# A change to a kernel

A Trainium2 kernel in raw Bass. Each change is traced through the code before it is run; then its result is given, and at the end why.

## The inputs

From the reference program:

~~~python
D_MODEL = 1024
BATCH = 1
SEQ = 256
DEPTH = 1
CHUNK = 64
P_DIM = 256
SB_HEAD_DIM = 64
SB_WIDTH = 3 * D_MODEL // 8
SB_HEADS = SB_WIDTH // SB_HEAD_DIM
SB_QBLOCK = 128
ML_HEADS = 4
ML_WIDTH = 3 * D_MODEL // 8
ML_HEAD_DIM = ML_WIDTH // ML_HEADS
CONV_K = 4
SGU_WIDTH = D_MODEL - SB_WIDTH - ML_WIDTH
SGU_GROUPS = 4
SGU_GROUP_DIM = SGU_WIDTH // SGU_GROUPS
SGU_BLOCK = 128
IN_SPLITS = (SB_WIDTH, SB_WIDTH, SB_WIDTH, ML_WIDTH, ML_WIDTH, ML_WIDTH, ML_WIDTH, ML_HEADS, ML_HEADS, SGU_WIDTH, SGU_WIDTH)
N_IN = 3 * SB_WIDTH + 4 * ML_WIDTH + 2 * ML_HEADS + 2 * SGU_WIDTH
N_GROUPS = 4
EXPERTS_PER_GROUP = 8
N_EXPERTS = N_GROUPS * EXPERTS_PER_GROUP
TOP_K = 2
D_EXPERT = D_MODEL // 4
MOE_BLOCK = 512
EPS = 1e-6
F32 = jnp.float32
CONV_WIDTH = D_MODEL
CONV_TAPS = 31
DIFF_HEADS = 8
DIFF_HEAD_DIM = 64
DIFF_V_DIM = 2 * DIFF_HEAD_DIM
QK_WIDTH = DIFF_HEADS * 2 * DIFF_HEAD_DIM
ATTN_WIDTH = DIFF_HEADS * DIFF_V_DIM
ROPE_THETA = 500000.0
Q_BLOCK = 128
TOP_K_2 = 8
def setup_inputs(seed=0):
    out = dict(first_inputs(seed))
    for name, value in second_inputs(seed + 1).items():
        if name != "x":
            out[name + "_2"] = value
    return out
def setup_inputs(seed=0):
    import zlib
    import numpy as np
    out = dict(_drawn_inputs(seed))
    spreads = {}
    factors = {'conv_b': 3.664,
     'igate_b': 46.644,
     'sgu_ln_b': 3.869,
     'router_gb': 3.415,
     'router_eb': 2.961,
     'ple_norm_g': 2.904,
     'norm1_g_2': 2.667,
     'conv_dw_b_2': 4.176,
     'conv_ln_g_2': 3.118,
     'conv_ln_b_2': 7.364,
     'b_pw2_2': 5.397,
     'q_norm_g_2': 4.268,
     'k_norm_g_2': 5.502,
     'lambda_q1_2': 124.96,
     'lambda_k1_2': 124.312,
     'lambda_q2_2': 7.469,
     'lambda_k2_2': 4.346,
     'subln_g_2': 2.757}
    for name, (base, spread) in spreads.items():
        noise = np.random.default_rng([zlib.crc32(name.encode()), seed]).standard_normal(out[name].shape)
        drawn = base * np.exp(spread * noise) if base else spread * noise
        out[name] = __import__('jax').numpy.asarray(drawn.astype(out[name].dtype))
    for name, factor in factors.items():
        out[name] = (out[name] * factor).astype(out[name].dtype)
    return out
~~~

## The kernel

This version passes the check below. Parts that the changes do not touch are left out, as marked.

~~~python
import contextlib
import math
import numpy as np
import concourse.bass as bass
from concourse import mybir
F32 = mybir.dt.float32
I32 = mybir.dt.int32
BF16 = mybir.dt.bfloat16
F32R = mybir.dt.float32r
ALU = mybir.AluOpType
ACT = mybir.ActivationFunctionType
AX = mybir.AxisListType
P = 128
T = 256
TT = T // P
D = 1024
KC = D // P
# ... lines 18 to 25 left out
AH, AD = 8, 64
# ... lines 27 to 34 left out
JOB = 32
PER = 4
JOBS = 80
# ... lines 38 to 61 left out
def moe_sp_first(sp, m, ev, first, last):
    for e in range(first, last):
# ... lines 64 to 103 left out
def part_out(act, m, ev, part):
    for t in range(TT):
# ... lines 106 to 108 left out
        act.copy(m.tok3[:, part * TT + t, :].rearrange("q (k p) -> q k p", k=KC),
# ... lines 110 to 130 left out
def moe_act(act, m, ev, ps):
    def rows_out(at, r):
        act.wait_ge(ev(m.p + "T"), at)
        act.copy(m.xsT[:, 4 * r:4 * r + 4, :].rearrange("p a b -> p (a b)"), ps[:, BT, :]).then_inc(ev(m.p + "Te"), 1)
# ... lines 135 to 147 left out
def moe_dve(dve, m, ev, ps):
    def onehot(g):
        first = [dve.value_load(m.lst[0:1, bass.ds(g + (4 + h) * JOBS, 1)], min_val=0, max_val=2 * T - JOB) for h in range(2)]
        for j in range(PER):
            e = dve.value_load(m.lst[0:1, bass.ds(g + j * JOBS, 1)], min_val=0, max_val=m.E - 1)
            dve.tensor_tensor(m.oneh[:, :, JOB * j:JOB * j + JOB],
                              m.iota[:, bass.ds(first[j // 2], JOB)].unsqueeze(1).to_broadcast([P, TT, JOB]),
                              m.pos[:, :, bass.ds(e, 1)].to_broadcast([P, TT, JOB]), ALU.is_equal)
            dve.tensor_copy(m.tgs[:, :, 1 + j:2 + j], m.gate[:, :, bass.ds(e, 1)])
# ... lines 157 to 171 left out
    def one(g):
        dve.wait_ge(ev(m.p + "silu"), g + 1)
        dve.tensor_tensor(m.hid, m.sg, ps[:, BG, 256:512], ALU.mult).then_inc(ev(m.p + "hid"), 1)
        dve.wait_ge(ev(m.p + "hT"), g + 1)
# ... lines 176 to 179 left out
        dve.tensor_scalar(m.S, m.iota[:, T:2 * T], m.sc[:, 0:1], None, ALU.is_equal).then_inc(ev(m.p + "S"), 1)
# ... lines 181 to 192 left out
def moe_pe(pe, m, ev, ps):
# ... lines 194 to 229 left out
    def one(g, i, which, first):
# ... lines 231 to 233 left out
        if first:
# ... lines 235 to 251 left out
        last.then_inc(ev(m.p + "hT"), 1)
# ... lines 253 to 255 left out
        if first:
# ... lines 257 to 265 left out
    for i in range(m.NQ):
        g = window_end(pe, m, i - 1) if i else 0
        one(g, i, (0, 1, 2, 3), True)
        for h, which in enumerate(((0, 1, 0, 1), (2, 3, 2, 3))):
# ... lines 270 to 291 left out
        last = pe.matmul(ps[0:E, BT, 0:1], m.mask[:, t, :], m.ones[:, 0:1], start=(t == 0), stop=(t == TT - 1))
# ... lines 293 to 298 left out
        last = pe.transpose(ps[0:1, BT, i * JOBS:(i + 1) * JOBS], m.job[0:JOBS, i:i + 1], m.ident[0:JOBS, 0:JOBS])
    last.then_inc(ev(m.p + "jobrows"), 1)
def route_lists_dve(dve, m, ev, ps):
# ... lines 302 to 314 left out
    dve.tensor_reduce(m.rank[0:E, :], m.more[0:E, :], AX.X, ALU.add)
# ... lines 316 to 358 left out
    dve.tensor_reduce(m.abcd, m.picked, AX.X, ALU.add)
# ... lines 360 to 377 left out
def build_program(nc, A, out):
    ctx = contextlib.ExitStack()
    with ctx:
# ... lines 381 to 383 left out
        def ev(name):
            if name not in sems:
                sems[name] = nc.alloc_semaphore(name=name)
            return sems[name]
# ... lines 388 to 397 left out
        hT = big[:, TT * D:TT * D + KC * T].rearrange("p (k t) -> p k t", k=KC)
# ... lines 399 to 427 left out
        ps = ctx.enter_context(nc.psum_tensor("ps", [P, 8, 512], F32))
# ... lines 429 to 466 left out
        def moe_buffers(prefix, E, most):
# ... lines 468 to 480 left out
            m.gate = take("gate", [P, TT, E])
# ... lines 482 to 520 left out
        def load_gu1(eng, slot, e, sem):
            for j, w in enumerate((A["w_gate"], A["w_up"])):
# ... lines 523 to 530 left out
        qT = mc("qT", [P, AH, T])
        kT = mc("kT", [P, AH, T])
        v_tm = mc("v_tm", [P, TT, D])
        gc = mc("gc", [P, TT, D])
        pbuf = mc("pbuf", [P, 2, 2, 3 * P])
# ... lines 536 to 541 left out
        st2 = mc("st2", [P, 128])
        rot = mc("rot", [P, 2, TT, 8])
        lnm = mc("lnm", [P, T])
        qk_sq = qT.rearrange("p a b -> p (a b)").rearrange("p (t d) -> p t d", t=TT)
        gc_c = gc.rearrange("p t d -> p (t d)").rearrange("p (c t) -> p c t", c=KC)
        aT = mc("aT", [P, 3 * P])
        q_tm, k_tm, o_tm = kT.rearrange("p a b -> p (a b)").rearrange("p (t d) -> p t d", t=TT), hn_tm, hn_tm
        ga = uT.rearrange("p a b -> p (a b)")[:, 0:TT * D].rearrange("p (t d) -> p t d", t=TT)
# ... lines 550 to 582 left out
        loads = []
        def slot_view(slot, k, n):
            return ring[:, slot, 0:k * n].rearrange("p (k n) -> p k n", k=k)
        def add_load(src, k, n, by, value):
            nonlocal n_loads
            slot = n_loads % RING
            slot_total[slot] += 16
            loads.append(dict(dst=slot_view(slot, k, n), src=src, slot=slot, free=slot_user[slot], here=slot_total[slot]))
            slot_user[slot] = (by, value)
            n_loads += 1
            return len(loads) - 1
        down_total = [0] * DOWN_SLOTS
        def add_moe(m):
            m.before = slot_user[:]
            m.gu_total, m.down_total = slot_total[:], down_total[:]
            base = n_loads % RING
            m.gu_slot = lambda at: (base + at % GU_SLOTS) % RING if at % GU_SLOTS < RING else RING
            for e in range(m.E):
                slot_total[m.gu_slot(e)] += m.gu_inc
                down_total[e % DOWN_SLOTS] += 16
            for slot in range(RING):
                slot_user[slot] = (m.p + "acc", 1)
        L_IN = [add_load(colblock(w_in, c * 384, 384), KC, 384, "proj", n)
                for c, n in enumerate((5, 8, 10, 14, 18, 20, 22))]
        L_IN.append(add_load(colblock(w_in, 2696, 512), KC, 512, "proj", 24))
        L_ADA = [add_load(colblock(A["w_ada_2"][0], n * 512, 512), KC, 512, "ada_part", n + 1) for n in range(12)]
        L_OUT = [add_load(colblock(A["w_out"][0], n * 512, 512), KC, 512, "o_proj", 2 * n + 2) for n in range(2)]
        N_MIX = len(loads)
        add_moe(m1)
        L_PLE = [add_load(colblock(A["ple_gate_w"][0], n * 512, 512), KC, 512, "ple_g", 2 * n + 2) for n in range(2)]
        L_PROJ = add_load(A["ple_proj_w"][0].rearrange("(k p) n -> p k n", p=P), 2, D, "ple_p", 4)
        w_in2 = A["w_in_2"][0]
        def cols2(c, by, value):
# ... lines 616 to 622 stand in the diff
        L_SD = add_load(A["w_sh_down_2"][0].rearrange("(k p) n -> p k n", p=P), 2, D, "sh_d", 1)
        add_moe(m2)
        NUM = (7, 3)
        def load(sp, i):
            x = loads[i]
            if x["free"]:
                sp.wait_ge(ev(x["free"][0]), x["free"][1])
            sp.dma_start(x["dst"], x["src"]).then_inc(ev(f"w_in{x['slot']}"), 16)
        def norm(act, ready, name):
            act.preload_act_table(ACT.Ln)
            if ready:
                act.wait_ge(ev(ready), 1)
            for t in range(TT):
                act.activation(parts[:, t, :], x_tm[:, t, :], ACT.Square, accum_out=stat[:, t:t + 1])
            act.drain()
            act.activation(stat[:, 2:4], stat[:, 0:2], ACT.Ln, scale=1.0 / D, bias=EPSC)
            act.drain()
            act.activation(stat[:, 4:6], stat[:, 2:4], ACT.Exp, scale=-0.5).then_inc(ev(name), 1)
        def chunks_out(act, name, done, gain=None):
            for c in range(KC):
                act.wait_ge(ev(name), c // 2 + 1)
                kw = {} if gain is None else dict(scale=cols[:, gain + c:gain + c + 1])
                act.activation(hT[:, c, :], ps[:, 4 + c // 2, (c % 2) * T:(c % 2 + 1) * T], ACT.Copy, **kw)
            act.drain().then_inc(ev(done), 1)
        def scale_rows(dve, name, gain=None, out=hn_tm):
            dve.wait_ge(ev(name), 1)
            for t in range(TT):
                if gain is None:
                    dve.tensor_scalar(out[:, t, :], x_tm[:, t, :], stat[:, 4 + t:5 + t], None, ALU.mult)
                else:
                    dve.scalar_tensor_tensor(out[:, t, :], x_tm[:, t, :], stat[:, 4 + t:5 + t], gain, ALU.mult,
                                             ALU.mult)
        def arrived(pe, i):
            pe.wait_ge(ev(f"w_in{loads[i]['slot']}"), loads[i]["here"])
        def transposes(pe, src, bank0, name):
            for c in range(KC):
                for t in range(TT):
                    last = pe.transpose(ps[:, bank0 + c // 2, (c % 2) * T + t * P:(c % 2) * T + (t + 1) * P],
                                        src[:, t, c * P:(c + 1) * P], ident[:])
                if c % 2:
                    last.then_inc(ev(name), 1)
        with nc.Block() as first:
            @first.sync
            def _(sp):
# ... lines 667 to 669 left out
                def rowdma(dst, src):
                    sp.dma_start(dst, src).then_inc(ev("rows_in"), 16)
# ... lines 672 to 705 left out
            @first.gpsimd
# ... lines 707 to 766 left out
            @first.scalar
            def _(act):
# ... lines 769 to 777 left out
                act.copy(cols[:], ps[:, 7, 0:N_ROWS])
                act.copy(cols96[:], ps[0:MLD, 7, 64:104])
                act.drain().then_inc(ev("cols_ready"), 1)
                for c in range(KC):
                    act.wait_ge(ev("h_T"), c // 2 + 1)
                    act.activation(hT[:, c, :], ps[:, c // 2, (c % 2) * T:(c % 2 + 1) * T], ACT.Copy,
# ... lines 784 to 787 left out
                def take(dst, view, func=ACT.Copy, **kw):
                    nonlocal g
                    act.wait_ge(ev("proj"), g + 1)
                    act.activation(dst, view(ps[:, g % 4, :]), func, **kw).then_inc(ev("proj_evac"), 1)
# ... lines 792 to 821 left out
                def ada(n):
# ... lines 823 to 825 left out
                    act.copy(adap[:], ps[:, 2, :]).then_inc(ev("ada_row"), 1)
# ... lines 827 to 850 left out
                act.copy(gcol, ps[:, 2, 0:16].rearrange("p (t c) -> p t c", t=TT))
# ... lines 852 to 871 left out
                for c in range(KC):
                    act.wait_ge(ev("y_T"), c // 2 + 1)
                    act.activation(hT[:, c, :], ps[:, 4 + c // 2, (c % 2) * T:(c % 2 + 1) * T], ACT.Copy,
# ... lines 875 to 891 left out
                act.copy(pT.rearrange("p a b -> p (a b)"), ps[:, 0, :]).then_inc(ev("pT_ready"), 1)
# ... lines 893 to 898 left out
            @first.vector
            def _(dve):
# ... lines 901 to 908 left out
                dve.reciprocal(stat[:, 16:24], stat[:, 16:24])
# ... lines 910 to 966 left out
                dve.tensor_reduce(mean, v4, AX.X, ALU.add)
# ... lines 968 to 974 left out
                dve.tensor_reduce(var, sq, AX.X, ALU.add).then_inc(ev("sgu_var"), 1)
# ... lines 976 to 993 left out
                def sumsq(dst, src, junk, shape3):
                    dve.tensor_tensor(junk, src, src, ALU.mult)
                    dve.drain()
                    return dve.tensor_reduce(dst, junk, AX.X, ALU.add)
# ... lines 998 to 1033 left out
                dve.reciprocal(stat[:, 40:48], stat[:, 40:48])
# ... lines 1035 to 1042 left out
                for t in range(TT):
                    dve.tensor_reduce(stat[:, 24 + 4 * t:28 + 4 * t],
                                      scratch[:, t, 0:MLW].rearrange("p (h d) -> p h d", h=MLH), AX.X, ALU.add)
# ... lines 1046 to 1101 left out
                dve.tensor_tensor(m1.gate, er, m1.mask, ALU.mult)
                dve.drain()
                dve.tensor_reduce(stat[:, 18:20], m1.gate, AX.X, ALU.add)
# ... lines 1105 to 1107 left out
                dve.reciprocal(stat[:, 18:20], stat[:, 18:20])
                dve.drain()
                for t in range(TT):
                    dve.tensor_scalar(m1.gate[:, t, :], m1.gate[:, t, :], stat[:, 18 + t:19 + t], None, ALU.mult)
# ... lines 1112 to 1133 left out
            @first.tensor
            def _(pe):
# ... lines 1136 to 1153 left out
                for j in range(2):
                    group(MLH, T, lambda k: gate_w[:, k, j * MLH:(j + 1) * MLH], lambda k: hT[:, k, :])
                for i, (kind, m) in enumerate([("T", P), ("T", P), ("tok", 0), ("T", MLD), ("T", MLD), ("tok", 0), ("tok", 0),
                                               ("tok", 0)]):
                    w = loads[L_IN[i]]["dst"]
                    arrived(pe, L_IN[i])
                    if kind == "T":
                        for c in range(384 // m):
                            last = group(m, T, lambda k: w[:, k, c * m:(c + 1) * m], lambda k: hT[:, k, :])
                    else:
                        n = w.shape[2]
                        for t in range(TT):
                            last = group(P, n, lambda k: hT[:, k, t * P:(t + 1) * P], lambda k: w[:, k, :])
# ... lines 1167 to 1169 left out
                def ada(n):
                    w = loads[L_ADA[n]]["dst"]
                    arrived(pe, L_ADA[n])
# ... lines 1173 to 1217 left out
                for t in range(TT):
                    for j, r in enumerate((3, 6)):
# ... lines 1220 to 1272 left out
                for n in range(2):
                    w = loads[L_OUT[n]]["dst"]
                    arrived(pe, L_OUT[n])
                    for t in range(TT):
                        for k in range(KC):
                            last = pe.matmul(ps[:, 2 * n + t, :], hT[:, k, t * P:(t + 1) * P], w[:, k, :],
# ... lines 1279 to 1284 left out
                for t in range(TT):
                    for k in range(KC):
                        last = pe.matmul(ps[:, 4 + t, 0:36], hT[:, k, t * P:(t + 1) * P], rw[:, k, :], start=(k == 0),
                                         stop=(k == KC - 1))
                    last.then_inc(ev("router"), 1)
                for b in range(4):
                    pe.matmul(ps[:, b, :], zero[:], hn_tm[:, 0, 0:512], start=True, stop=True)
                route_lists_pe(pe, m1, ev, ps)
                moe_pe(pe, m1, ev, ps)
                pe.wait_ge(ev("hn3_ready"), 1)
                pe.wait_ge(ev("p_in"), 16)
                for c in range(2):
                    for t in range(TT):
                        last = pe.transpose(ps[:, 0, c * T + t * P:c * T + (t + 1) * P], p_tm[:, t, c * P:(c + 1) * P], ident[:])
                last.then_inc(ev("p_T"), 1)
                transposes(pe, hn_tm, 4, "h3_T")
                pe.wait_ge(ev("h3T_ready"), 1)
                pe.wait_ge(ev("pT_ready"), 1)
                for n in range(2):
                    arrived(pe, L_PLE[n])
                    w = loads[L_PLE[n]]["dst"]
                    for t in range(TT):
                        for k in range(KC):
                            last = pe.matmul(ps[:, 4 + 2 * n + t, :], hT[:, k, t * P:(t + 1) * P], w[:, k, :], start=(k == 0),
                                             stop=(k == KC - 1))
                        last.then_inc(ev("ple_g"), 1)
                arrived(pe, L_PROJ)
                w = loads[L_PROJ]["dst"]
                for n in range(2):
                    for t in range(TT):
                        for k in range(2):
                            last = pe.matmul(ps[:, 2 * n + t, :], pT[:, k, t * P:(t + 1) * P], w[:, k, n * 512:(n + 1) * 512],
                                             start=(k == 0), stop=(k == 1))
# ... lines 1318 to 1323 stand in the diff
                def small(dst, src, name="c2_in"):
                    sp.dma_start(dst, src).then_inc(ev(name), 16)
                def vec(v, n=D):
                    return v.to_broadcast([P, n])
                small(bcn[:, 0:D], vec(A["norm1_g_2"]), "n3_in")
                small(bcn[:, D:2 * D], vec(mod[:, D:2 * D]), "n3_in")
                small(bcs, vec(mod[:, 0:D]), "n3_in")
                dw = A["conv_dw_2"][0].rearrange("k (c p) -> (k c) p", p=P)
                for j in range(2):
                    small(drows[:, j, :], dw[124 * j:124 * j + 124, :])
                for j, nm in enumerate(("conv_dw_b_2", "conv_ln_g_2", "conv_ln_b_2")):
                    small(crows[KC * j:KC * j + KC, :], A[nm][0].rearrange("(c p) -> c p", p=P))
                small(qg[:, 0, :], vec(A["q_norm_g_2"], AD))
                small(qg[:, 1, :], vec(A["k_norm_g_2"], AD))
                small(subg, vec(A["subln_g_2"], 2 * AD))
                for j, nm in enumerate(("lambda_q1_2", "lambda_k1_2", "lambda_q2_2", "lambda_k2_2")):
                    small(lqk[:, j, :], vec(A[nm], AD))
                for t in range(TT):
                    small(posi[:, t:t + 1], A["positions_2"][0, t * P:(t + 1) * P].rearrange("(p a) -> p a", a=1))
                for i in (L_A + L_QKV)[RING:]:
                    load(sp, i)
                for i in L_G:
                    load(sp, i)
                sp.wait_ge(ev("at_s"), AH)
                sp.dma_start(bcu[:, 0, :], vec(A["b_pw2_2"])).then_inc(ev("bcu_in"), 16)
                sp.dma_start(bcu[:, 1, :], vec(mod[:, 2 * D:3 * D])).then_inc(ev("bcu_in"), 16)
                for i in L_PW + L_O2 + [L_SGU, L_SD]:
                    load(sp, i)
                moe_sp_first(sp, m2, ev, 0, 2)
                sp.wait_ge(ev("h5_ready"), 1)
                small(bc2[:, 0, :], vec(A["norm2_g_2"]), "n4_in")
                small(bc2[:, 1, :], vec(mod[:, 4 * D:5 * D]), "n4_in")
                small(bc2[:, 2, :], vec(mod[:, 3 * D:4 * D]), "n4_in")
                small(rw2, A["w_router_2"][0].rearrange("(k p) n -> p k n", p=P), "rw2_in")
                small(rb2, vec(A["router_bias_2"], 64), "rw2_in")
                sp.wait_ge(ev("h6_ready"), 1)
                sp.dma_start(g2row[:], vec(mod[:, 5 * D:6 * D])).then_inc(ev("g2_in"), 16)
                moe_sp_first(sp, m2, ev, 2, PER)
                moe_sp(sp, m2, ev)
                for t in range(TT):
                    for n in range(2):
                        sp.wait_ge(ev("out_ready"), 2 * t + n + 1)
                        sp.dma_start(out[0].rearrange("(t p) d -> p t d", p=P)[:, t, n * 512:(n + 1) * 512],
                                     out_tm[:, t, n * 512:(n + 1) * 512]).then_inc(ev("stored"), 16)
                sp.wait_ge(ev("stored"), 64)
            @second.gpsimd
            def _(pool):
                pool.memset(uT[:, :, 0:UPAD], 0.0)
                pool.memset(cmask, 0.0)
                for j in range(ROT):
                    pool.memset(invf[:, j:j + 1], float(np.float32(THETA) ** np.float32(-j / ROT)))
                pool.drain()
                blk = cmask.rearrange("p (a c) -> p a c", a=3)[:, 0:3:2, :]
                pool.affine_select(out=blk, in_=blk, compare_op=ALU.is_ge, fill=-1e30, base=0,
                                   pattern=[[0, 2], [-1, P]], channel_multiplier=1)
                pool.drain().then_inc(ev("c2_consts"), 1)
                pool.wait_ge(ev("h6_ready"), 1)
# ... lines 1381 to 1386 stand in the diff
                act.copy(cc, ps[:, 0, 256:280])
                act.drain().then_inc(ev("dw_ready"), 1)
                chunks_out(act, "h5_T", "h5T_ready")
                for c in range(KC):
                    act.wait_ge(ev("u_proj"), 2 * c + 2)
                    act.activation(gc_c[:, c, :], ps[:, 2 * (c % 2) + 1, 0:T], ACT.Sigmoid)
                    act.copy(uT[:, c, UPAD:], ps[:, 2 * (c % 2), 0:T])
                    act.drain().then_inc(ev("u_out"), 1)
                for g in range(12):
                    act.wait_ge(ev("qkv"), g + 1)
                    dst = (q_tm, k_tm, v_tm)[g // 4]
                    act.copy(dst[:, g % 2, (g % 4) // 2 * 512:(g % 4) // 2 * 512 + 512], ps[:, 4 + g % 4, :]).then_inc(
                        ev("qkv_out"), 1)
                    if g == 3:
                        act.drain()
                        act.activation(qk_sq, q_tm, ACT.Square).then_inc(ev("qk_sq"), 1)
                act.drain()
                act.wait_ge(ev("ang"), 1)
                act.activation(rot.rearrange("p a t j -> p (a t j)"), rot.rearrange("p a t j -> p (a t j)"),
                               ACT.Sin).then_inc(ev("rot_ready"), 1)
                act.wait_ge(ev("lam_dot"), 1)
                act.activation(st2[:, 64:66], st2[:, 64:66], ACT.Exp).then_inc(ev("lam_exp"), 1)
                for j in range(2):
                    s32 = st2[:, 32 * j:32 * j + 32]
                    act.preload_act_table(ACT.Ln)
                    act.wait_ge(ev("qk_ss"), j + 1)
                    if j == 0:
                        act.activation(qk_sq, k_tm[:], ACT.Square).then_inc(ev("qk_sq"), 1)
# ... lines 1415 to 1425 stand in the diff
                        for t, (a, b) in enumerate(((0, P), (P, 3 * P))):
                            v = pbuf[:, h % 2, mp, a:b]
                            j = 4 * (h % 2) + 2 * mp + t
# ... lines 1429 to 1439 stand in the diff
                for h in range(AH):
# ... lines 1441 to 1451 stand in the diff
                        act.wait_ge(ev("c_norm"), 1)
                        for c in range(KC):
                            act.activation(convT[:, c, :], convT[:, c, :], ACT.Silu, scale=cc[:, KC + c:KC + c + 1],
                                           bias=cc[:, 2 * KC + c:2 * KC + c + 1])
                        act.drain().then_inc(ev("s_ready"), 1)
                act.wait_ge(ev("o_ss"), 1)
                act.activation(st2[:, 0:16], st2[:, 0:16], ACT.Ln, scale=1.0 / (2 * AD), bias=EPSC)
                act.drain()
                act.activation(st2[:, 0:16], st2[:, 0:16], ACT.Exp, scale=-0.5).then_inc(ev("o_rstd"), 1)
                for gt in (ga, gc):
                    act.activation(gt, gt, ACT.Sigmoid).then_inc(ev("gates_sig"), 1)
                chunks_out(act, "y2_T", "y2T_ready")
                norm(act, "h5_ready", "rstd6")
                chunks_out(act, "h6_T", "h6T_ready")
                part_out(act, m2, ev, 0)
                for t in range(TT):
                    act.wait_ge(ev("router2"), t + 1)
                    act.activation(scr[:, t, :], ps[:, t, 0:64], ACT.Sigmoid).then_inc(ev("scores"), 1)
                part_out(act, m2, ev, 1)
                for k in range(2):
                    act.wait_ge(ev("sh_gu"), k + 1)
                    act.activation(shs[:, k, :], ps[:, 4 + k, 0:T], ACT.Silu).then_inc(ev("sh_silu"), 1)
                part_out(act, m2, ev, 2)
                moe_act(act, m2, ev, ps)
            @second.vector
            def _(dve):
                def modulated(name, bc, sc, sh):
                    dve.scalar_tensor_tensor(sc, sc, 1.0, bc, ALU.add, ALU.mult)
                    dve.drain()
                    scale_rows(dve, name, sc)
                    dve.drain()
                    for t in range(TT):
# ... lines 1484 to 1489 left out
                posf = st2[:, 66:68]
# ... lines 1491 to 1495 left out
                turns = st2[:, 96:112].rearrange("p (t j) -> p t j", t=TT)
# ... lines 1497 to 1515 left out
                lp = st2[:, 64:66]
                for j in range(2):
                    dve.tensor_tensor(lqk[:, 2 * j, :], lqk[:, 2 * j, :], lqk[:, 2 * j + 1, :], ALU.mult)
                    dve.drain()
                    dve.tensor_reduce(lp[:, j:j + 1], lqk[:, 2 * j, :], AX.X, ALU.add)
                dve.tensor_scalar(subg, subg, 1.0 - LAMBDA0, None, ALU.mult)
                dve.drain().then_inc(ev("lam_dot"), 1)
                def conv(*chunks):
                    dve.wait_ge(ev("u_out"), chunks[-1] + 1)
# ... lines 1525 to 1535 left out
                def qk_norm(j, x):
                    dve.wait_ge(ev("qkv_out"), 4 * j + 4)
                    xs = x[:].rearrange("p t (g d) -> p (t g) d", d=AD)
                    s32 = st2[:, 32 * j:32 * j + 32]
                    dve.wait_ge(ev("qk_sq"), j + 1)
                    dve.tensor_reduce(s32, qk_sq.rearrange("p t (g d) -> p (t g) d", d=AD), AX.X, ALU.add).then_inc(
# ... lines 1542 to 1548 left out
                    g4 = gc.rearrange("p t (r g j) -> p t r g j", g=16, j=ROT)
                    for t in range(TT):
# ... lines 1551 to 1553 left out
                        for r, (a, b) in enumerate(((x1, cos), (x2, sin), (x2, cos), (x1, sin))):
                            dve.tensor_tensor(g4[:, t, r], a, b, ALU.mult)
                        dve.drain()
                        dve.tensor_tensor(x1, g4[:, t, 0], g4[:, t, 1], ALU.subtract)
                        dve.tensor_tensor(x2, g4[:, t, 2], g4[:, t, 3], ALU.add)
                    dve.drain().then_inc(ev("k2_ready" if j else "q2_ready"), 1)
                dve.wait_ge(ev("dw_ready"), 1)
                conv(0, 1)
                conv(2, 3)
                conv(4, 5)
                conv(6, 7)
                dve.drain().then_inc(ev("conv2"), 1)
                qk_norm(0, q_tm)
                qk_norm(1, k_tm)
                dve.wait_ge(ev("lam_exp"), 1)
                nlam = st2[:, 68:69]
                dve.tensor_tensor(nlam, lp[:, 1:2], lp[:, 0:1], ALU.subtract)
                dve.drain()
                dve.tensor_scalar(nlam, nlam, -LAMBDA0, None, ALU.add)
                dve.drain()
                def maxima(h):
                    dve.wait_ge(ev("at_s"), h + 1)
                    for mp in range(2):
                        for t, (a, b) in enumerate(((0, P), (P, 3 * P))):
                            j = 4 * (h % 2) + 2 * mp + t
                            dve.tensor_tensor_reduce(out=pbuf[:, h % 2, mp, a:b], in0=ps[:, 4 + 2 * (h % 2) + mp, a:b],
                                                     in1=cmask[:, a:b], scale=1.0, scalar=-3e38, op0=ALU.add, op1=ALU.max,
                                                     accum_out=st2[:, 72 + j:73 + j])
                    j = 72 + 4 * (h % 2)
                    dve.drain()
                    dve.tensor_scalar(st2[:, j:j + 4], st2[:, j:j + 4], -AD ** -0.5, None, ALU.mult).then_inc(ev("at_max"), 1)
                maxima(0)
                dve.wait_ge(ev("c_sum"), 1)
                dve.tensor_scalar(lnm, ps[:, 0, 0:T], 1.0 / D, None, ALU.mult)
# ... lines 1588 to 1624 stand in the diff
                dve.wait_ge(ev("o_rstd"), 1)
                dve.tensor_tensor(of, of, st2[:, 0:16].unsqueeze(2).to_broadcast([P, 16, 2 * AD]), ALU.mult)
                dve.drain()
                dve.tensor_tensor(of, of, subg.unsqueeze(1).to_broadcast([P, 16, 2 * AD]), ALU.mult)
                dve.wait_ge(ev("gates_sig"), 1)
                dve.drain()
                dve.tensor_tensor(of, of, gf, ALU.mult)
                dve.wait_ge(ev("gates_sig"), 2)
                dve.wait_ge(ev("bcu_in"), 32)
                for n in range(2):
                    for t in range(TT):
                        half = slice(n * 512, (n + 1) * 512)
                        tmp = v_tm[:, t, half]
                        dve.wait_ge(ev("pw"), 2 * n + t + 1)
                        dve.tensor_tensor(tmp, ps[:, 2 * n + t, :], bcu[:, 0, half], ALU.add)
                        dve.drain()
                        dve.tensor_tensor(tmp, tmp, gc[:, t, half], ALU.mult)
                        dve.drain()
                        dve.tensor_tensor(gc[:, t, half], tmp, o_tm[:, t, half], ALU.add)
                dve.drain().then_inc(ev("y2_ready"), 1)
                for n in range(2):
                    for t in range(TT):
                        half = slice(n * 512, (n + 1) * 512)
                        dve.wait_ge(ev("o2"), 2 * n + t + 1)
                        dve.tensor_tensor(v_tm[:, t, half], ps[:, 2 * n + t, :], bcu[:, 1, half], ALU.mult)
                        dve.drain()
                        dve.tensor_tensor(x_tm[:, t, half], x_tm[:, t, half], v_tm[:, t, half], ALU.add)
                dve.drain().then_inc(ev("h5_ready"), 1)
                dve.wait_ge(ev("n4_in"), 48)
                modulated("rstd6", bc2[:, 0, :], bc2[:, 1, :], bc2[:, 2, :])
                dve.drain().then_inc(ev("h6_ready"), 1)
                dve.wait_ge(ev("rw2_in"), 32)
# ... lines 1657 to 1691 left out
                dve.tensor_tensor(m2.gate, scr, m2.mask, ALU.mult)
                dve.drain()
                dve.tensor_reduce(stat[:, 18:20], m2.gate, AX.X, ALU.add)
                dve.drain()
                dve.reciprocal(stat[:, 18:20], stat[:, 18:20])
                dve.drain()
                for t in range(TT):
                    dve.tensor_scalar(m2.gate[:, t, :], m2.gate[:, t, :], stat[:, 18 + t:19 + t], ROUTED_SCALE, ALU.mult, ALU.mult)
# ... lines 1700 to 1713 left out
                        dve.tensor_tensor(out_tm[:, t, half], out_tm[:, t, half], x_tm[:, t, half], ALU.add).then_inc(
                            ev("out_ready"), 1)
            @second.tensor
            def _(pe):
                def product(bank, lhs, rhs, name=None, kk=KC, start=True):
                    for k in range(kk):
                        last = pe.matmul(bank, lhs(k), rhs(k), start=(k == 0 and start), stop=(k == kk - 1))
                    if name:
                        last.then_inc(ev(name), 1)
                def tok_tile(t):
                    return lambda k: hT[:, k, t * P:(t + 1) * P]
                pe.wait_ge(ev("c2_in"), 16 * 14)
                for j in range(2):
                    pe.transpose(ps[:, 0, 124 * j:124 * j + 124], drows[:, j, :], ident[0:124, 0:124])
                pe.transpose(ps[:, 0, 256:280], crows, ident[0:3 * KC, 0:3 * KC]).then_inc(ev("dw_T"), 1)
                pe.wait_ge(ev("hn5_ready"), 1)
                transposes(pe, hn_tm, 4, "h5_T")
                pe.wait_ge(ev("h5T_ready"), 1)
                for c in range(KC):
                    a, b = loads[L_A[2 * (c // 4)]], loads[L_A[2 * (c // 4) + 1]]
                    if c % 4 == 0:
                        arrived(pe, L_A[2 * (c // 4)])
                        arrived(pe, L_A[2 * (c // 4) + 1])
                    if c >= 2:
                        pe.wait_ge(ev("u_out"), c - 1)
                    for j, w in enumerate((a["dst"], b["dst"])):
                        product(ps[:, 2 * (c % 2) + j, 0:T], lambda k: w[:, k, (c % 4) * P:(c % 4 + 1) * P],
                                lambda k: hT[:, k, :], "u_proj")
                for g in range(12):
                    if g % 2 == 0:
                        arrived(pe, L_QKV[g // 2])
                    if g >= 4:
# ... lines 1746 to 1757 stand in the diff
                        pe.wait_ge(ev("at_max"), h - 1)
                    for mp in range(2):
                        b, bank = AD * mp, ps[:, 4 + 2 * (h % 2) + mp, :]
                        q, k = qT[b:b + AD, h, :], kT[b:b + AD, h, :]
# ... lines 1762 to 1797 stand in the diff
                for n in range(2):
                    arrived(pe, L_PW[n])
                    w = loads[L_PW[n]]["dst"]
                    for t in range(TT):
                        product(ps[:, 2 * n + t, :], lambda k: convT[:, k, t * P:(t + 1) * P], lambda k: w[:, k, :], "pw")
                pe.wait_ge(ev("y2_ready"), 1)
                transposes(pe, gc, 4, "y2_T")
                pe.wait_ge(ev("y2T_ready"), 1)
                for n in range(2):
                    arrived(pe, L_O2[n])
                    w = loads[L_O2[n]]["dst"]
                    for t in range(TT):
                        product(ps[:, 2 * n + t, :], tok_tile(t), lambda k: w[:, k, :], "o2")
                pe.wait_ge(ev("h6_ready"), 1)
                transposes(pe, hn_tm, 4, "h6_T")
                pe.wait_ge(ev("h6T_ready"), 1)
                pe.wait_ge(ev("rw2_in"), 32)
                for t in range(TT):
                    product(ps[:, t, 0:64], tok_tile(t), lambda k: rw2[:, k, :], "router2")
                arrived(pe, L_SGU)
                w = loads[L_SGU]["dst"]
                for j in range(4):
                    product(ps[:, 4 + j, 0:T], lambda k: w[:, k, j * P:(j + 1) * P], lambda k: hT[:, k, :], "sh_gu")
                pe.wait_ge(ev("sh_hid"), 1)
                pe.wait_ge(ev("scores"), 2)
                arrived(pe, L_SD)
                w = loads[L_SD]["dst"]
                for t in range(TT):
                    for n in range(2):
                        product(ps[:, 2 * t + n, :], lambda k: shT[:, k, t * P:(t + 1) * P],
                                lambda k: w[:, k, n * 512:(n + 1) * 512], kk=2)
                pe.drain().then_inc(ev("sh_d"), 1)
# ... lines 1830 to 1855 left out
~~~

## The check

Each version is built for the chip and then run in the instruction-level simulator with its race detector on. The run must end, and the outputs must be finite and agree with the reference within bounds. A version can fail by a data race, a semaphore race, a deadlock, NaN or inf, wrong values, a read of memory that it has not written, or a refusal by the build. The simulator fills memory that was never written with NaN and refuses most reads of bytes that still belong to an earlier tile. The race detector takes semaphore waits and drains, with what follows from them, as order. Queue order serves between TensorE's matmuls and transposes, except in the row-tile case below; on another engine it does not order a compute instruction's write after an earlier compute instruction's read, whatever the distance. It also counts as data races, when nothing orders them, two engines on one PSUM bank and 32-partition quadrant, reads included; two matmuls from different row tiles of one tiling mode into one bank and quadrant; and two Pool instructions in which different Q7 cores both read or both write the same 16 partitions, the cores being counted from each operand's start partition. A wait on an engine's compute instruction covers its earlier compute instructions. Most reads of SBUF or PSUM bytes last written under another tensor's name are refused, padding included.

## Change 1, to the kernel above

~~~diff
--- before.py
+++ after.py
@@ -616,7 +616,7 @@
             return add_load(colblock(w_in2, 512 * c, 512), KC, 512, by, value)
         L_A = [cols2(c, "u_proj", v) for c, v in ((0, 8), (2, 8), (1, 16), (3, 16))]
         L_QKV = [cols2(4 + c, "qkv", 2 * c + 2) for c in range(6)]
-        L_G = [cols2(10 + c, "gates2", 2 * c + 2) for c in range(4)]
+        L_G = [cols2(10 + (c + 2) % 4, "gates2", 2 * c + 2) for c in range(4)]
         L_PW = [add_load(colblock(A["w_pw2_2"][0], n * 512, 512), KC, 512, "pw", 2 * n + 2) for n in range(2)]
         L_O2 = [add_load(colblock(A["w_out_2"][0], n * 512, 512), KC, 512, "o2", 2 * n + 2) for n in range(2)]
         L_SGU = add_load(colblock(A["w_sh_gu_2"][0], 0, 512), KC, 512, "sh_gu", 4)
@@ -1318,6 +1318,8 @@
                         last.then_inc(ev("ple_p"), 1)
         renew()
         nc.all_engine_barrier()
+        def gate_bank(g):
+            return (2, 3, 0, 2, 0, 1, 0, 1)[g]
         with nc.Block() as second:
             @second.sync
             def _(sp):
@@ -1381,6 +1383,11 @@
                 moe_pool(pool, m2, ev)
             @second.scalar
             def _(act):
+                def gate_out(g):
+                    act.wait_ge(ev("gates2"), g + 1)
+                    dst = (ga, gc)[g // 4]
+                    act.copy(dst[:, g % 2, (g % 4) // 2 * 512:(g % 4) // 2 * 512 + 512], ps[:, gate_bank(g), :]).then_inc(
+                        ev("gates2_out"), 1)
                 norm(act, None, "rstd5")
                 act.wait_ge(ev("dw_T"), 1)
                 act.copy(dwc.rearrange("p c k -> p k c"), ps[:, 0, 0:248].rearrange("p (k c) -> p k c", c=KC))
@@ -1415,11 +1422,17 @@
                     act.activation(s32, s32, ACT.Ln, scale=1.0 / AD, bias=EPSC)
                     act.drain()
                     act.activation(s32, s32, ACT.Exp, scale=-0.5).then_inc(ev("qk_rstd"), 1)
+                    if j == 0:
+                        act.wait_ge(ev("conv2"), 1)
+                        gate_out(0)
+                        gate_out(1)
                 for j, dst in enumerate((qT, kT)):
                     for c in range(KC):
                         act.wait_ge(ev("qk_T"), 4 * j + c // 2 + 1)
                         act.copy(dst[:, c, :], ps[:, 4 + c // 2, (c % 2) * T:(c % 2 + 1) * T])
                     act.drain().then_inc(ev("qkT_ready"), 1)
+                    if j == 0:
+                        gate_out(2)
                 def weights(h):
                     act.wait_ge(ev("at_max"), h + 1)
                     for mp in range(2):
@@ -1429,11 +1442,6 @@
                             act.activation(v, v, ACT.Exp, scale=AD ** -0.5, bias=st2[:, 72 + j:73 + j],
                                            accum_out=st2[:, 80 + j:81 + j])
                     act.drain().then_inc(ev("at_p"), 1)
-                def gate_out(g):
-                    act.wait_ge(ev("gates2"), g + 1)
-                    dst = (gc, ga)[g // 4]
-                    act.copy(dst[:, g % 2, (g % 4) // 2 * 512:(g % 4) // 2 * 512 + 512], ps[:, g % 2, :]).then_inc(
-                        ev("gates2_out"), 1)
                 weights(0)
                 act.wait_ge(ev("cen"), 1)
                 act.activation(gc_c, convT, ACT.Square).then_inc(ev("c_sq"), 1)
@@ -1441,11 +1449,13 @@
                     if h + 1 < AH:
                         weights(h + 1)
                     if h == 0:
+                        gate_out(3)
                         act.wait_ge(ev("c_ss"), 1)
                         act.activation(lnm, ps[:, 1, 0:T], ACT.Ln, scale=1.0 / D, bias=EPSC)
                         act.drain()
                         act.activation(lnm, lnm, ACT.Exp, scale=-0.5).then_inc(ev("c_rstd"), 1)
-                    gate_out(h)
+                    if h % 2:
+                        gate_out(4 + h // 2)
                     act.wait_ge(ev("at_T"), h + 1)
                     act.copy(aT, ps[:, 2, 0:3 * P]).then_inc(ev("at_Te"), 1)
                     if h == 0:
@@ -1588,37 +1598,42 @@
                 dve.drain()
                 dve.tensor_tensor(convT, convT, lnm.unsqueeze(1).to_broadcast([P, KC, T]), ALU.subtract)
                 dve.drain().then_inc(ev("cen"), 1)
+                def head_out(h):
+                    dve.wait_ge(ev("at_o"), h + 1)
+                    ot = o_tm[:, :, h * P:(h + 1) * P]
+                    dve.tensor_copy(ot, ps[:, 3, (h % 2) * 2 * P:(h % 2) * 2 * P + 2 * P].rearrange(
+                        "p (t d) -> p t d", t=TT)).then_inc(ev("at_oe"), 1)
+                    dve.drain()
+                    osq = lnm.rearrange("p (t d) -> p t d", t=TT)
+                    dve.tensor_tensor(osq, ot, ot, ALU.mult)
+                    dve.drain()
+                    dve.tensor_reduce(st2[:, 0:16].rearrange("p (t h) -> p t h", t=TT)[:, :, h], osq, AX.X, ALU.add)
                 for h in range(AH):
                     if h + 1 < AH:
                         if h >= 1:
                             dve.wait_ge(ev("at_T"), h)
                         maxima(h + 1)
+                    dve.wait_ge(ev("at_p"), h + 1)
+                    j = 80 + 4 * (h % 2)
+                    dve.reciprocal(st2[:, j:j + 4], st2[:, j:j + 4])
+                    dve.drain()
+                    dve.tensor_scalar(st2[:, j + 2:j + 4], st2[:, j + 2:j + 4], nlam, None, ALU.mult)
+                    dve.drain()
+                    for t, (a, b) in enumerate(((0, P), (P, 3 * P))):
+                        p1 = pbuf[:, h % 2, 1, a:b]
+                        dve.tensor_scalar(p1, p1, st2[:, j + 2 + t:j + 3 + t], None, ALU.mult)
+                    dve.drain()
+                    for t, (a, b) in enumerate(((0, P), (P, 3 * P))):
+                        p0, p1 = pbuf[:, h % 2, 0, a:b], pbuf[:, h % 2, 1, a:b]
+                        last = dve.scalar_tensor_tensor(p0, p0, st2[:, j + t:j + t + 1], p1, ALU.mult, ALU.add)
+                    last.then_inc(ev("at_a"), 1)
                     if h == 0:
                         dve.wait_ge(ev("c_rstd"), 1)
                         dve.tensor_tensor(convT, convT, lnm.unsqueeze(1).to_broadcast([P, KC, T]), ALU.mult)
                         dve.drain().then_inc(ev("c_norm"), 1)
-                    dve.wait_ge(ev("at_p"), h + 1)
-                    j = 80 + 4 * (h % 2)
-                    dve.reciprocal(st2[:, j:j + 4], st2[:, j:j + 4])
-                    dve.drain()
-                    dve.tensor_scalar(st2[:, j + 2:j + 4], st2[:, j + 2:j + 4], nlam, None, ALU.mult)
-                    dve.drain()
-                    for t, (a, b) in enumerate(((0, P), (P, 3 * P))):
-                        p1 = pbuf[:, h % 2, 1, a:b]
-                        dve.tensor_scalar(p1, p1, st2[:, j + 2 + t:j + 3 + t], None, ALU.mult)
-                    dve.drain()
-                    for t, (a, b) in enumerate(((0, P), (P, 3 * P))):
-                        p0, p1 = pbuf[:, h % 2, 0, a:b], pbuf[:, h % 2, 1, a:b]
-                        last = dve.scalar_tensor_tensor(p0, p0, st2[:, j + t:j + t + 1], p1, ALU.mult, ALU.add)
-                    last.then_inc(ev("at_a"), 1)
-                    dve.wait_ge(ev("at_o"), h + 1)
-                    ot = o_tm[:, :, h * P:(h + 1) * P]
-                    dve.tensor_copy(ot, ps[:, 3, 0:2 * P].rearrange("p (t d) -> p t d", t=TT)).then_inc(ev("at_oe"), 1)
-                    dve.drain()
-                    osq = lnm.rearrange("p (t d) -> p t d", t=TT)
-                    dve.tensor_tensor(osq, ot, ot, ALU.mult)
-                    dve.drain()
-                    dve.tensor_reduce(st2[:, 0:16].rearrange("p (t h) -> p t h", t=TT)[:, :, h], osq, AX.X, ALU.add)
+                    else:
+                        head_out(h - 1)
+                head_out(AH - 1)
                 dve.drain().then_inc(ev("o_ss"), 1)
                 of = o_tm[:].rearrange("p t (h d) -> p (t h) d", d=2 * AD)
                 gf = ga[:].rearrange("p t (h d) -> p (t h) d", d=2 * AD)
@@ -1746,12 +1761,25 @@
                         pe.wait_ge(ev("qkv_out"), g - 3)
                     w = loads[L_QKV[g // 2]]["dst"]
                     product(ps[:, 4 + g % 4, :], tok_tile(g % 2), lambda k: w[:, k, :], "qkv")
+                def gate(g, first=True, last=True):
+                    if first and g % 2 == 0:
+                        arrived(pe, L_G[g // 2])
+                    w = loads[L_G[g // 2]]["dst"]
+                    for k in range(0 if first else KC // 2, KC if last else KC // 2):
+                        mm = pe.matmul(ps[:, gate_bank(g), :], hT[:, k, (g % 2) * P:(g % 2 + 1) * P], w[:, k, :],
+                                       start=(k == 0), stop=(k == KC - 1))
+                    if last:
+                        mm.then_inc(ev("gates2"), 1)
+                pe.wait_ge(ev("u_out"), KC)
+                gate(0)
+                gate(1)
                 pe.wait_ge(ev("qkv_out"), 12)
-                for j, x in enumerate((q_tm, k_tm)):
-                    pe.wait_ge(ev(("q2_ready", "k2_ready")[j]), 1)
-                    if j:
-                        pe.wait_ge(ev("qkT_ready"), 1)
-                    transposes(pe, x, 4, "qk_T")
+                pe.wait_ge(ev("q2_ready"), 1)
+                transposes(pe, q_tm, 4, "qk_T")
+                gate(2)
+                pe.wait_ge(ev("k2_ready"), 1)
+                pe.wait_ge(ev("qkT_ready"), 1)
+                transposes(pe, k_tm, 4, "qk_T")
                 pe.wait_ge(ev("qkT_ready"), 2)
                 def scores(h):
                     if h >= 2:
@@ -1762,36 +1790,38 @@
                         pe.matmul(bank[:, 0:P], q[:, 0:P], k[:, 0:P], start=True, stop=True)
                         last = pe.matmul(bank[:, P:3 * P], q[:, P:T], k, start=True, stop=True)
                     last.then_inc(ev("at_s"), 1)
-                def gate(g):
-                    if g % 2 == 0:
-                        arrived(pe, L_G[g // 2])
-                    if g >= 2:
-                        pe.wait_ge(ev("gates2_out"), g - 1)
-                    w = loads[L_G[g // 2]]["dst"]
-                    product(ps[:, g % 2, :], tok_tile(g % 2), lambda k: w[:, k, :], "gates2")
                 scores(0)
                 pe.wait_ge(ev("conv2"), 1)
+                pe.wait_ge(ev("gates2_out"), 3)
                 product(ps[:, 0, 0:T], lambda k: ones[:, 0:P], lambda k: convT[:, k, :], "c_sum")
                 scores(1)
+                gate(3)
                 pe.wait_ge(ev("c_sq"), 1)
                 product(ps[:, 1, 0:T], lambda k: ones[:, 0:P], lambda k: gc_c[:, k, :], "c_ss")
                 for h in range(AH):
                     if 0 < h < AH - 1:
                         scores(h + 1)
-                    if h == 1:
+                    if h == 2:
                         pe.wait_ge(ev("c_rstd"), 1)
-                    gate(h)
+                    if h == 4:
+                        pe.wait_ge(ev("gates2_out"), 5)
+                    if h == 6:
+                        pe.wait_ge(ev("gates2_out"), 6)
+                    gate(4 + h // 2, first=(h % 2 == 0), last=(h % 2 == 1))
                     pe.wait_ge(ev("at_a"), h + 1)
-                    if h:
-                        pe.wait_ge(ev("at_oe"), h)
+                    if h == 0:
+                        pe.wait_ge(ev("gates2_out"), 4)
                     for j in range(3):
                         last = pe.transpose(ps[:, 2, j * P:(j + 1) * P], pbuf[:, h % 2, 0, j * P:(j + 1) * P], ident[:])
                     last.then_inc(ev("at_T"), 1)
                     pe.wait_ge(ev("at_Te"), h + 1)
                     vs = [v_tm[:, t, h * P:(h + 1) * P] for t in range(TT)]
-                    pe.matmul(ps[:, 3, 0:P], aT[:, 0:P], vs[0], start=True, stop=True)
-                    pe.matmul(ps[:, 3, P:2 * P], aT[:, P:2 * P], vs[0], start=True, stop=False)
-                    pe.matmul(ps[:, 3, P:2 * P], aT[:, 2 * P:3 * P], vs[1], start=False, stop=True).then_inc(ev("at_o"), 1)
+                    if h >= 2:
+                        pe.wait_ge(ev("at_oe"), h - 1)
+                    o = (h % 2) * 2 * P
+                    pe.matmul(ps[:, 3, o:o + P], aT[:, 0:P], vs[0], start=True, stop=True)
+                    pe.matmul(ps[:, 3, o + P:o + 2 * P], aT[:, P:2 * P], vs[0], start=True, stop=False)
+                    pe.matmul(ps[:, 3, o + P:o + 2 * P], aT[:, 2 * P:3 * P], vs[1], start=False, stop=True).then_inc(ev("at_o"), 1)
                 pe.wait_ge(ev("at_oe"), AH)
                 pe.wait_ge(ev("gates2_out"), 8)
                 pe.wait_ge(ev("s_ready"), 1)
~~~

### Trace

1. Hunks in order.
 - `L_G` columns are permuted: c=0..3 give 12, 13, 10, 11.
 - `gate_bank(g)` is new: banks 2,3,0,2,0,1,0,1.
 - `gate_out` moves up on ScalarE. Its destination becomes `(ga, gc)[g // 4]` and its source `ps[:, gate_bank(g), :]`.
 - ScalarE calls `gate_out(0)`, `gate_out(1)` after `conv2`, `gate_out(2)` after the q transposes, `gate_out(3)` at h=0, and `gate_out(4 + h // 2)` at odd h.
 - VectorE: `head_out(h)` reads half a bank 3, chosen by h%2. It is called one head late, after `at_a`, and `c_norm` moves after `at_a`.
 - TensorE: `gate` takes halves of K. Gates 0 to 2 move before and between the qk transposes, gate 3 after `scores(1)`, gates 4 to 7 are spread over pairs of heads.
 - TensorE: the `at_oe` wait becomes `h - 1` for h >= 2, placed before the bank 3 matmuls, whose outputs go to offset `(h % 2) * 2 * P`.

2. Does the column order match the new destinations? Before, g=0..3 used columns 10, 11 into gc and g=4..7 used 12, 13 into ga. Now g=0..3 use 12, 13 into ga and g=4..7 use 10, 11 into gc. With g//2 selecting the load and `(g % 4) // 2 * 512` the half, each value lands where it did.

3. Is ga free early? It is a view of `uT`, which the convolution reads. `act.wait_ge(ev("conv2"), 1)` precedes `gate_out(0)`, and `conv2` follows all four `conv` calls and a drain. gc is still the rotary scratch `g4` and then `gc_c`, but its first gate write is `gate_out(4)` at h=1. By then ScalarE has passed `c_ss`, so TensorE has read `gc_c`, and the VectorE rotary work precedes `cen`. Both are clear.

4. Early gate banks. Gates 0 and 1 take banks 2 and 3; `pe.wait_ge(ev("u_out"), KC)` says ScalarE has emptied banks 0 to 3 of the u products. Gate 2 takes bank 0, under the same wait. VectorE's convolution reads no PSUM in the lines shown, though its body is left out. The c_sum product into bank 0 waits `gates2_out` 3. Gate 3 into bank 2 is behind the same wait, which covers gate 0's evacuation.

5. Later gate banks. Gate 4 starts in bank 0 at h=0. The c_sum read by VectorE precedes `cen`, ScalarE's `c_sq` waits for `cen`, and TensorE waits `c_sq`. Gate 5 in bank 1 starts at h=2 behind `c_rstd`, after ScalarE's Ln read of bank 1. Gate 6 in bank 0 at h=4 waits `gates2_out` 5, hence gate 4 is out. Gate 7 in bank 1 at h=6 waits 6, hence gate 5 is out. The split accumulation keeps `start` at k=0 only, and no other matmul enters that bank between its halves (heads use banks 2, 3 and 4 to 7).

6. Bank 2 transposes. At h=0, `gates2_out` 4 covers gate 3. At h=1, bank 2 was last read by `act.copy(aT, ...)`, and TensorE had already waited `at_Te` 1. This holds for each h.

7. Could it deadlock? ScalarE reaches `gate_out(0)` after `qk_rstd` 1; that needs `qk_ss` 1, produced by `qk_norm(0)` after `conv2`. TensorE issues gates 0 and 1 without needing q2. The L_G loads wait on earlier ring users, whose events are qkv or gates2 values already produced ahead of the gate that needs them, as far as the printed lines show (RING is left out).
 - h=0: VectorE `maxima(1)` needs `at_s` 2, issued before gate 3. ScalarE `weights(1)` needs `at_max` 2, then `gate_out(3)` needs `gates2` 4, then c_ss. TensorE then issues half of gate 4 and waits `at_a` 1, which, once `maxima(1)` has run, needs only `at_p` 1.
 - h=1: TensorE `scores(2)`, second half of gate 4, `at_a` 2. ScalarE `weights(2)` then `gate_out(4)` at `gates2` 5, already issued.
 - h=7: `head_out(6)`, then `head_out(7)` needs `at_o` 8, whose matmuls need `at_oe` 6, given by `head_out(5)` at h=6.
 No cycle appears.

8. Bank 3, the head outputs. VectorE iteration h=1 runs `maxima(2)`, the scaling, `last.then_inc(ev("at_a"), 1)` (at_a = 2), and then `head_out(0)`: wait `at_o` 1, and `dve.tensor_copy(ot, ps[:, 3, 0:256]...)`. TensorE iteration h=1 waits `at_a` 2, transposes to bank 2, waits `at_Te` 2, skips the `if h >= 2` wait, and writes `ps[:, 3, 256:512]`. The bytes are disjoint. Is the bank? Both touch bank 3, a 512-column fp32 bank, on all 128 partitions, from two engines. The Trainium skill's PSUM page says engines on one bank and quadrant collide even at disjoint columns.

9. Does any other chain order that pair? Read before write: the signal after the read is `at_oe` 1. TensorE first waits it at h=2 (`h - 1` = 1). The path through `at_Te` 2 is ScalarE's: `weights(2)` waits `at_max` 3, incremented by `maxima(2)` before `head_out(0)`; `gate_out(4)` waits TensorE; the aT copy waits `at_T` 2. None follows the read. Write before read: `head_out(0)` waits only `at_o` 1, from the head 0 matmuls, and the head 1 matmuls come later. The pair is unordered both ways.

10. Middle trip, h=4: TensorE waits `at_oe` 3, meaning heads 0 to 2 are copied. VectorE's `head_out(3)` comes after `at_a` 5, and TensorE's write for head 4 also starts from `at_a` 5. It is unordered again. Last trip, h=7: `at_oe` 6 covers heads 0 to 5, and `head_out(6)` still reads bank 3. The removed wait `at_oe` >= h had closed this.

11. Remaining places. `osq` in `lnm` at h=1 comes after the c_norm multiply and drain. `pbuf` reuse by `maxima(h + 1)` still waits `at_T` h. `st2[:, 0:16]` is written by `head_out` after q's norm is done with it. The o_tm writes over q_tm come after the q transposes through `qkT_ready`. No new operand is illegal: VectorE reads one PSUM tensor at fp32.

12. Forecast: the permutation, gate banks and waits hold. The ping-pong of bank 3 halves leaves a TensorE write and a VectorE read on one bank and quadrant with no order, first at head 1 against head 0's evacuation and on every head after it. The bytes differ, so values alone would not show it, but the detector takes this as a data race.

Verdict before the run: it fails with a data race (chance of passing: 4 in 100).

### Result

The version failed with a data race.

~~~text
PsumBankConflict: PSUM bank conflict (core 0): PE WRITE(ps) and the earlier DVE READ(ps) both use PSUM bank 3, partitions 0-31, and nothing orders them: the earlier instruction is DVE instruction #749 and engine PE is only synchronized with DVE instructions through #748.
Prior Instruction I-10380 : DVE TensorCopy wait:S[at_o]>=1 out=[dt.float32@big_set:[[20128, 128], [1024, 2], [1, 128]]] in=[dt.float32@ps_set+1536:[[4096, 128], [1, 256]]]  update:S[at_oe]++1
Current Instruction I-11935 :  PE Matmult wait:S[at_Te]>=2 out=[dt.float32@ps_set+1792:[[4096, 128], [1, 128]]] in=[dt.float32@big_set+12656:[[20128, 128], [1, 128]], dt.float32@big_set+19744:[[20128, 128], [1, 128]]] start_tensor_calc=True stop_tensor_calc=True tile_size=(128, 128) tile_position=(0, 0) 
~~~

## Trying a fix

Step 9 found this fault: DVE instruction #749 is head 0's evacuation, and I-11935 is head 1's matmul into bank 3. PE is synchronized through #748 only, because the `if h >= 2` wait counts one head too few. Every head from 1 on needs `at_oe` h before its bank 3 matmuls.

~~~diff
--- before.py
+++ after.py
@@ -1817,6 +1817,6 @@
                     pe.wait_ge(ev("at_Te"), h + 1)
                     vs = [v_tm[:, t, h * P:(h + 1) * P] for t in range(TT)]
-                    if h >= 2:
-                        pe.wait_ge(ev("at_oe"), h - 1)
+                    if h:
+                        pe.wait_ge(ev("at_oe"), h)
                     o = (h % 2) * 2 * P
                     pe.matmul(ps[:, 3, o:o + P], aT[:, 0:P], vs[0], start=True, stop=True)
~~~

`at_oe` h follows `head_out(h - 1)`, so each bank 3 read precedes the next head's matmuls, and `at_o` orders the other direction. The risk is a cycle: `head_out(h - 1)` needs `at_a` h + 1 issued and `at_o` h, both reached before the new wait matters, and its `maxima(h + 1)` needs scores issued earlier in the same trip. None appears. The gate banks looked ordered, so only a fault in left-out lines or the final values remains. Chance of passing: 92 in 100.

The patched version passed the check.

The run confirms that `at_oe` h before head h's bank 3 matmuls orders every head and brings no deadlock; the patched version was not run on a chip. The patch cures the fault. It gives up the overlap that the two halves aimed at, so the offsets `o` stay but buffer nothing. The late `head_out` and the moved gates remain. At head 1 the failing wait is skipped altogether, besides counting one head too few later. No other printed place needs mending.

## Why change 1 failed

The deciding rule is on the Trainium skill's PSUM page: two engines on one bank and quadrant collide even at disjoint columns. Before the change, `pe.wait_ge(ev("at_oe"), h)` under `if h:` stood ahead of the transposes and protected these lines. A chip would be harmed if the accesses overlap: error 1004, and the colliding read mostly returns wrong data. No chip run is shown.

The trace in hindsight. Steps 8 and 9 decided it, naming the exact pair.

Step 11 is false where it says "The o_tm writes over q_tm": the line `q_tm, k_tm, o_tm = kT...` binds `o_tm` to `hn_tm`, shared with `k_tm`, while `q_tm` lies in `kT`. The order needed is after the k transposes, and `qkT_ready` 2 gives it.

Step 12 says that "values alone would not show it" because the bytes differ. That fits the simulator only: on a chip a read that collides can return wrong data although the columns are disjoint.

Steps 4 and 7 rested partly on left-out lines, the convolution body and RING. The patched version keeps the gate banks, the moved gates and the late `head_out`, so its pass settles those doubts for the simulator.

To carry over. When a change double-buffers a PSUM result by halves of one bank and loosens the evacuation wait, check that the TensorE write and the other engine's read are still ordered by bank and quadrant, not merely disjoint in columns.
